# A change to a kernel

A Trainium2 kernel in Tile. Each change is traced through the code before it is run; then its result is given, and at the end why.

## The inputs

From the reference program:

~~~python
D_MODEL = 1024
BATCH = 1
SEQ = 256
DEPTH = 2
GRID_W = 64
CTX_LEN = 256
EPS = 1e-6
F32 = jnp.float32
D_MIX = D_MODEL
N_MIXERS = 4
D_GROUP = D_MIX // N_MIXERS
HY_ORDER = 2
HY_HEADS = 4
HY_SHORT = 3
HY_EMB = 33
HY_BANDS = (HY_EMB - 1) // 2
HY_FFN = 64
HY_TARGET = 1e-2
HY_FAST_PCT = 0.3
HY_SLOW_PCT = 1.5
GM_CHUNK = 128
GM_HEADS = 4
CV_WIDTH = 31
CV_GROUPS = 4
MLA_HEADS = 4
MLA_NOPE = 64
MLA_ROPE = 32
MLA_V = 64
MLA_Q_RANK = 192
MLA_KV_RANK = 128
ROPE_BASE = 10000.0
ATTN_BLOCK = 128
N_EXPERTS = 16
N_EXPERT_GROUPS = 4
EXPERTS_PER_GROUP = N_EXPERTS // N_EXPERT_GROUPS
TOP_K = 2
GROUP_SCORE_TOPK = 2
D_EXPERT = 512
HY_COLS = (HY_ORDER + 1) * D_GROUP
GM_COLS = 2 * D_GROUP
CV_COLS = 2 * D_GROUP
MQ_COLS = MLA_Q_RANK
MKV_COLS = MLA_KV_RANK + MLA_ROPE
HY_OFF = 0
GM_OFF = HY_OFF + HY_COLS
CV_OFF = GM_OFF + GM_COLS
MQ_OFF = CV_OFF + CV_COLS
MKV_OFF = MQ_OFF + MQ_COLS
IN_COLS = MKV_OFF + MKV_COLS
kernel_name = "hybrid_hymba_flow_block"
~~~

The reference program's inputs, by name, type and shape:

~~~text
x: float32 [1, 256, 1024]
c: float32 [1, 1024]
ctx: float32 [1, 256, 1024]
c_ctx: float32 [1024]
ada_w: float32 [2, 1024, 6144]
ada_b: float32 [2, 6144]
norm1_g: float32 [2, 1024]
norm2_g: float32 [2, 1024]
w_in: float32 [2, 1024, 2144]
hy_short_w: float32 [2, 3, 768]
hy_short_b: float32 [2, 768]
hy_f_w1: float32 [2, 33, 64]
hy_f_b1: float32 [2, 64]
hy_f_freq: float32 [2, 64]
hy_f_w2: float32 [2, 64, 64]
hy_f_b2: float32 [2, 64]
hy_f_w3: float32 [2, 64, 1024]
hy_bias: float32 [2, 2, 256]
gm_ln_g: float32 [2, 256]
gm_ln_b: float32 [2, 256]
gm_ws: float32 [2, 4, 128, 128]
gm_bs: float32 [2, 4, 128]
cv_dw_w: float32 [2, 31, 256]
cv_dw_b: float32 [2, 256]
cv_ln_g: float32 [2, 256]
cv_ln_b: float32 [2, 256]
mla_qa_norm: float32 [2, 192]
w_uq: float32 [2, 192, 384]
mla_kva_norm: float32 [2, 128]
w_ukv: float32 [2, 128, 512]
mix_norm_g: float32 [2, 1024]
w_out: float32 [2, 1024, 1024]
w_router: float32 [1024, 16]
router_bias: float32 [16]
exp_w_gate: float32 [2, 16, 1024, 512]
exp_w_up: float32 [2, 16, 1024, 512]
exp_w_down: float32 [2, 16, 512, 1024]
final_norm_g: float32 [1024]
~~~

## The kernel

This version passes the check below. Parts that the changes do not touch are left out, as marked.

~~~python
import math
from contextlib import ExitStack
import numpy as np
import concourse.bass as bass
import concourse.tile as tile
from concourse import mybir
from concourse._compat import with_exitstack
F32 = mybir.dt.float32
F32R = mybir.dt.float32r
I32 = mybir.dt.int32
AF = mybir.ActivationFunctionType
OP = mybir.AluOpType
# ... lines 13 to 16 left out
D = 1024
# ... lines 18 to 22 left out
ARING = 3
WIDE, MOST = (3, 5), (1, 99)
BANKS = {"tp": 1, "md": 1, "pj": 2, "sc": 2, "ob": 2}
# ... lines 26 to 29 left out
BLK = 64
# ... lines 31 to 40 left out
    at, out = 0, {}
# ... lines 42 to 45 left out
CONST, NCONST = _offsets([
    ("ident", 128), ("ones", 128), ("sel", 2), ("sel8", 8), ("df", 1024),
# ... lines 48 to 59 left out
MISC, NMISC = _offsets([("ct", 256), ("n1g", 16), ("n2g", 16), ("adab", 192), ("wr", 256), ("rb", 16)])
PIECES = [['ckv', 'mix', 'cq0', 'cva0', 'cvb0', 'hv0', 'hx0', 'hx1', 'cva1', 'cvb1', 'hx2', 'hx3', 'gmu0', 'hv1', 'gmu1', 'gv0', 'gv1'], ['ckv', 'mix', 'cva0', 'cvb0', 'cq0', 'hv0', 'cva1', 'cvb1', 'hv1', 'hx2', 'hx3', 'hx0', 'hx1', 'gv0', 'gv1', 'gmu0', 'gmu1']]
RANKS = [(7, 2, 6, 1, 3, 4, 3, 8), (4, 4, 2, 1, 2, 6, 2, 8)]
TURNS = [4 * (p % 4) + 3 - p // 4 for p in range(NE)]
class Loom:
    def __init__(self):
        self.t, self.tasks, self.events, self.spent = 0.0, [], {}, 0.0
    def add(self, gen, rank):
        self.tasks.append([rank, len(self.tasks), gen, self.t, None])
    def fire(self, name, delay=0.0):
        self.events[name] = self.t + self.spent + delay
# ... lines 71 to 99 left out
def hybrid_block_kernel(ctx: ExitStack, tc: tile.TileContext, xin, const, fconst, par, fpar, misc, fng,
                        ada, win, wout, exps, out, dump=None, upto=99):
    nc = tc.nc
    P = 128
    kc = ctx.enter_context(tc.tile_pool(name="kc", bufs=1))
    ring = ctx.enter_context(tc.tile_pool(name="ring", bufs=1))
    psp = ctx.enter_context(tc.tile_pool(name="psp", bufs=1, space=PSUM))
    drp = ctx.enter_context(tc.tile_pool(name="drp", bufs=1, space=DRAM))
    def right(name, bufs=1):
        return tc.tile_pool(name=name, bufs=bufs, side="right")
    def bank(tag="tp"):
        return psp.tile([P, 512], F32, name="b_" + tag, tag=tag, bufs=BANKS[tag])
    class Ring:
        def __init__(self, pool, size, tag=None):
            self.pool, self.size, self.tag, self.users, self.tiles = pool, size, tag, [], []
        def next(self, n, again):
# ... lines 116 to 121 left out
            else:
                self.tiles.append(self.pool.tile([P, CH], F32, name="w", tag=self.tag, bufs=self.size))
            return self.tiles[-1]
    class Stream:
# ... lines 126 to 131 left out
        def pump(self, most=1 << 30):
            while self.emitted < len(self.plan) and most:
# ... lines 134 to 136 left out
                for n, r in enumerate(self.rings if kind == "exp" else self.rings[:1]):
# ... lines 138 to 149 left out
        def take(self, *spec):
            assert self.plan[self.taken] == spec, (self.plan[self.taken], spec)
            self.taken += 1
            return self.held.pop(self.taken - 1)
        def done(self, n=1, skip=0):
            held = [i for i in range(self.taken) if i not in self.released]
            self.released.update(held[skip:skip + n])
            del self.loads[:]
            self.pump()
# ... lines 159 to 161 left out
    def source(kind, l, a):
        if kind == "ada":
            return ada[l * 24 + a]
        if kind == "win":
            return win[l, :, a * CH:min((a + 1) * CH, 17 * D)]
# ... lines 167 to 170 left out
    mods = Stream(Ring(ring, ARING, "m"))
    ada_first = [v * 4 + i for i in range(4) for v in (0, 1)]
    mods.plan = [("ada", 0, a) for a in ada_first + list(range(8, 24))] + [("ada", 1, a) for a in range(24)]
# ... lines 174 to 176 left out
    loom = Loom()
    def mm(out_, lhsT, rhs, beside=1, **kw):
        n = 1
        for d in rhs.shape[1:]:
            n *= d
        cols = lhsT.shape[1]
        tiles = (4 if cols <= 32 else 2 if cols <= 64 else 1) if "tile_position" in kw else 1
        if lhsT.dtype == F32:
            loom.spent += max(n * 4 / 2400.0, 0.21) / max(tiles, beside)
        else:
            loom.spent += max(n / 2400.0, 0.06)
        nc.tensor.matmul(out_, lhsT=lhsT, rhs=rhs, **kw)
    def transpose(out_, in_, idn):
        loom.spent += 0.215
        nc.tensor.transpose(out_, in_, idn)
    def open_wide(l, size):
        pool = ctx_wide.enter_context(tc.tile_pool(name=f"wide{l}", bufs=size))
# ... lines 194 to 206 left out
        at, n = CONST[name]
        return cst[:, at + a:at + (n if b is None else b)]
    def MS(name, a=0, b=None):
        at, n = MISC[name]
        return msc[:, at + a:at + (n if b is None else b)]
    ident = C("ident")
    ones = C("ones")
    mT = [kc.tile([P, 6, 8, 2], F32, name=f"mT{l}") for l in range(2)]
# ... lines 215 to 217 left out
    def inv_sqrt(pool, src, n, tag):
        r = tag if pool is None else pool.tile([P] + list(src.shape[1:]), F32, name=tag)
        nc.vector.tensor_scalar(r, src, 1.0 / n, EPS, op0=OP.mult, op1=OP.add)
        nc.gpsimd.tensor_tensor(r, r, half.to_broadcast(list(r.shape)) if len(r.shape) == 2 else
                                half[:, None, :].to_broadcast(list(r.shape)), op=OP.pow)
# ... lines 223 to 230 left out
    rowp = ctx.enter_context(tc.tile_pool(name="rowp", bufs=2))
    rp = ctx.enter_context(tc.tile_pool(name="rp", bufs=1))
    def mod_cols(l, a, tag="md"):
        v, i = divmod(a, 4)
        w = mods.take("ada", l, a)
        b = bank(tag)
        for k in range(8):
            g = k % 4
            mm(b[32 * g:32 * g + 32, :L], lhsT=sT[:, k, :], rhs=w[:, k * L:(k + 1) * L],
               start=(k < 4), stop=(k >= 4), tile_position=(0, 32 * g))
        mods.done()
        r = rowp.tile([P, L], F32, name="rows")
        if tag == "md":
# ... lines 244 to 248 left out
        for q in range(2):
            mm(b[:, 2 * q:2 * q + 2], lhsT=r[:, q * P:(q + 1) * P], rhs=C("sel"), start=True, stop=True)
        at = l * 96 + a * 4
        nc.vector.tensor_tensor(mT[l][:, v, 2 * i:2 * i + 2].rearrange("p q c -> p (q c)"), b[:, :4],
                                MS("adab", at, at + 4), op=OP.add)
    def mod_first():
        for a, t in zip(ada_first, T_ADA):
            yield ("at", t)
            yield from mod_cols(0, a)
            loom.fire(f"mod{a}", 0.5)
    def mod_wide(l, v, tag="md", wait=4.0):
        b = bank(tag)
        for i in range(4):
            w = mods.take("ada", l, 4 * v + i)
            for k in range(2):
                for g in range(4):
                    at = k * D + g * L
                    mm(b[32 * g:32 * g + 32, :L], lhsT=sT[:, 2 * i + k, :], rhs=w[:, at:at + L],
                       start=(i == 0 and k == 0), stop=(i == 3 and k == 1), tile_position=(0, 32 * g))
            mods.done()
            yield wait if i < 3 else 1.2
        r = rowp.tile([P, L], F32, name="rows")
        if tag == "md":
            nc.vector.tensor_copy(r, b[:, :L])
        else:
            nc.scalar.activation(r, b[:, :L], AF.Copy)
        yield 1.2
        b = bank(tag)
        for q in range(2):
            mm(b[:, 8 * q:8 * q + 8], lhsT=r[:, q * P:(q + 1) * P], rhs=C("sel8"), start=True, stop=True)
        at = l * 96 + v * 16
        nc.vector.tensor_tensor(mT[l][:, v].rearrange("p (g q) c -> p q g c", q=2),
# ... lines 281 to 292 stand in the diff
            nc.tensor.matmul(b[:, q * P:(q + 1) * P], lhsT=v[:, 4 * h + q, c:c + 1].to_broadcast([P, P]), rhs=ident,
                             start=True, stop=True)
        return b
    hbuf = drp.tile([512, D], F32, name="hbuf")
    kbuf = drp.tile([P, 5, 512], F32, name="kbuf")
    sums = drp.tile([1280, 512], F32, name="sums")
    xres, norms = {}, []
    fcs = {}
    def spectra(l, slot, KS):
        fs, w3 = fcs[f"fs{l}"], fcs[f"w3{l}"]
        def sine(src, b0):
            a = slot("sna")
            n = a[:64, L:]
            a = a[:64, :L]
            nc.vector.tensor_scalar(a, src, fs[:64, b0:b0 + 1], fs[:64, 0:1], op0=OP.add, op1=OP.mult)
            nc.vector.tensor_scalar(n, a, 1.0 / (2.0 * math.pi), MAGIC, op0=OP.mult, op1=OP.add)
            nc.vector.tensor_scalar(n, n, -MAGIC, None, op0=OP.add)
            nc.vector.scalar_tensor_tensor(a, n, -TWO_PI_HI, a, op0=OP.mult, op1=OP.add)
            nc.vector.scalar_tensor_tensor(a, n, -TWO_PI_LO, a, op0=OP.mult, op1=OP.add)
# ... lines 312 to 315 left out
        mm(b[:64, :L], lhsT=fs[:33, 3:67], rhs=fcs["fs0"][:33, L:2 * L], start=True, stop=True)
# ... lines 317 to 319 left out
        mm(b[:64, :L], lhsT=fs[:64, 67:131], rhs=h1, start=True, stop=True)
# ... lines 321 to 326 left out
        for o in range(2):
            for tt in range(2):
                b = bank("sc")
                mm(b, lhsT=h2[:, tt * P:(tt + 1) * P], rhs=w3[:64, o * 512:(o + 1) * 512], start=True, stop=True)
                k = slot("kk").rearrange("p (d c) -> p d c", d=2)
                nc.vector.tensor_tensor(k, b.rearrange("p (d c) -> p d c", d=2),
                                        fcs["fc"][:, 512 + tt * L:512 + (tt + 1) * L][:, None, :].to_broadcast([P, 2, L]),
# ... lines 334 to 346 left out
        for o in range(2):
            for j in range(2):
                mm(nb[:, 2 * o + j:2 * o + j + 1], lhsT=ka[2 * o][:, j * P:(j + 1) * P], rhs=ones[:, 0:1],
# ... lines 350 to 354 left out
        for j in range(4):
            mm(b[:, j * P:(j + 1) * P], lhsT=rn4[:, j:j + 1].to_broadcast([P, P]), rhs=ident, start=True, stop=True)
# ... lines 357 to 359 left out
        def spectrum(i, mat, src):
            b = bank("sc")
            for tt in range(2):
                mm(b, lhsT=mat(tt), rhs=src[tt].rearrange("p o c -> p (o c)"), start=(tt == 0), stop=(tt == 1))
# ... lines 364 to 377 left out
        loom.fire(f"spec{l}", 1.0)
    def mix(l):
        T = 4 if l == 0 else 2
        N = T * P
        S = N // L
        hp = late_ctx.enter_context(right(f"hp{l}"))
        wp = late_ctx.enter_context(right(f"wp{l}", 2))
        with ExitStack() as vctx:
            pp = vctx.enter_context(right(f"pp{l}"))
            sl = vctx.enter_context(right(f"sl{l}", SLOTS[l]))
            sm = vctx.enter_context(right(f"sm{l}", 3))
# ... lines 389 to 398 left out
            loom.events.clear()
            if l == 0:
                for t in range(4):
                    xres[t] = xp.tile([P, D], F32, name=f"x{t}")
                fs = [slot("fs") for _ in range(2)]
                w3 = wp.tile([P, 2, D], F32, name="w3", tag="ws")
                w3 = [w3[:, 0], w3[:, 1]]
                fc = wp.tile([P, 2, D], F32, name="fc", tag="ws")[:, 0]
# ... lines 407 to 415 left out
                mods.pump(1)
# ... lines 417 to 419 left out
                mods.pump(1)
# ... lines 421 to 423 left out
                mods.pump(1)
                q.dma_start(xres[2], xin[2])
                q.dma_start(xres[3], xin[3])
                mods.pump()
                nc.scalar.activation(sT.rearrange("p k m -> p (k m)"), MS("ct"), AF.Silu)
                loom.add(mod_first(), 0)
                loom.add(spectra(0, slot, KS), 1)
                loom.add(spectra(1, slot, [slot("KT") for _ in range(5)]), 2)
# ... lines 432 to 440 left out
                loom.add(late_loads(), 0)
            else:
# ... lines 443 to 446 left out
                nc.sync.dma_start(cst[:, at:at + 3 * D], const[:, at:at + 3 * D])
                loom.fire(f"spec{l}")
            hh = hp.tile([P, 8, 512], F32R, name="hh", tag="hh")
            hl = hp.tile([P, 8, 512], F32R, name="hl", tag="hl")
            def norm():
                ss = sm.tile([P, 4, 2], F32, name="ss", bufs=1)
                for t in range(4):
# ... lines 454 to 458 left out
                    else:
                        for h in range(2):
                            nc.scalar.activation(slot("junk"), src[h], AF.Square, accum_out=ss[:, t, h:h + 1])
                        s1 = sm.tile([P, 1], F32, name="s1")
                        nc.vector.tensor_add(s1, ss[:, t, 0:1], ss[:, t, 1:2])
                        r = inv_sqrt(sm, s1, D, "r1")
# ... lines 465 to 473 left out
                aT = sm.tile([P, 8, 2], F32, name="aT", bufs=1)
                for i in range(4):
# ... lines 476 to 486 left out
                    nc.vector.scalar_tensor_tensor(
                        aT[:, 2 * i:2 * i + 2], mT[l][:, 1, 2 * i:2 * i + 2], 1.0,
                        MS("n1g", l * 8 + 2 * i, l * 8 + 2 * i + 2)[:, :, None].to_broadcast([P, 2, 2]),
                        op0=OP.add, op1=OP.mult)
                    for c in range(2):
                        b = bs_[c]
                        h32 = slot("h32")
                        for e in range(2):
                            dt = 2 * i + e
                            es = slice(e * L, (e + 1) * L)
                            sc_, bi_ = aT[:, dt, c:c + 1], mT[l][:, 0, dt, c:c + 1]
# ... lines 498 to 504 left out
                    loom.fire(f"h{i}", 2.0)
                    yield 1.5 if l == 0 else 0.0
                loom.fire("h", 1.5)
# ... lines 508 to 510 left out
            def split(src, n=D):
                ws = wp.tile([P, 2, D], F32R, name="ws", tag="ws")
# ... lines 513 to 516 left out
            def mm3(dst, lhs, rhs, first, last, shared=False):
                for i, (a, b_) in enumerate(((0, 0), (1, 0), (0, 1))):
                    mm(dst, lhsT=lhs[a], rhs=rhs[b_], start=first and i == 0, stop=last and i == 2,
                       skip_group_check=shared)
            def tok_inv(groups, n, tag):
                b = bank()
                width = 0
                for g, parts in enumerate(groups):
# ... lines 525 to 530 left out
                    for t in range(width // P):
                        at = g * 4 + t
                        for i, sq in enumerate(sqs):
                            mm(b[:, at:at + 1], lhsT=sq[:, t * P:(t + 1) * P],
                               rhs=ones[:sq.shape[0], 0:1], start=(i == 0), stop=(i == len(sqs) - 1))
                v = b[:, :4 * len(groups)].rearrange("p (g t) -> p g t", t=4)[:, :, :width // P]
                r = inv_sqrt(sm, v, n, tag)
                yield 2.2
                return r
            def tok_bcast(r, g, width):
                b = bank()
                for t in range(width // P):
                    mm(b[:, t * P:(t + 1) * P], lhsT=r[:, g, t:t + 1].to_broadcast([P, P]), rhs=ident,
# ... lines 544 to 568 left out
            def gate_a(i):
                def f(b):
                    gl = sm.tile([P, S, L + 30], F32, name="gl", bufs=2)
# ... lines 572 to 576 left out
            def gate_b(i):
                def f(b):
# ... lines 579 to 588 left out
                    loom.fire(f"gate{i}", 2.0)
                return f
            def taps(i):
# ... lines 592 to 598 left out
                loom.fire(f"cvb{i}", 1.0)
# ... lines 600 to 613 left out
            def products():
# ... lines 615 to 617 left out
                for j, name in enumerate(PIECES[l]):
                    if j % 2 == 0:
                        w = main.take("win", l, j // 2)
                    wh, wl = split(w[:, (j % 2) * D:(j % 2 + 1) * D])
                    if j % 2 or j == len(PIECES[l]) - 1:
                        main.done()
                    if name in use:
# ... lines 625 to 634 left out
                        if delay is not None:
                            loom.fire(name, delay)
                    else:
# ... lines 638 to 649 left out
                        loom.fire(name, 0.5)
                    yield 0.0
                loom.fire("hfree")
            ya = []
            def attention():
# ... lines 655 to 657 left out
                rk_ = yield from tok_inv([[(ckv, P, 512)]], 128, "rk")
                b = bank()
                mm(b, lhsT=C("rep")[64:], rhs=kt[64:], start=True, stop=True)
# ... lines 661 to 665 left out
                for m in range(2):
                    b = bank()
                    mm(b, lhsT=R("ukv", m * P, (m + 1) * P), rhs=ckv, start=True, stop=True)
# ... lines 669 to 673 left out
                for m in range(2):
                    b = bank()
                    for t in range(2):
                        tt = 2 * m + t
                        mm(b[:, t * L:(t + 1) * L], lhsT=ckv[:, tt * P:(tt + 1) * P], rhs=R("ukv", L, 2 * L),
# ... lines 679 to 683 left out
                rq_ = yield from tok_inv([[(cq0, P, N), (mixs, 64, N)]], 192, "rq")
# ... lines 685 to 690 left out
                def qproj(m, n):
                    b = bank()
                    mm(b[:, :n], lhsT=R("uq", m * P, (m + 1) * P), rhs=cq0[:, :n], start=True, stop=False)
                    mm(b[:, :n], lhsT=R("uq", 512 + m * P, 512 + (m + 1) * P)[:64], rhs=mixs[:64, :n],
# ... lines 695 to 713 left out
                def scores(s, m, qt):
# ... lines 715 to 718 left out
                    for j in range(2):
                        r = slice(64 * j, 64 * j + 64)
                        mm(bs_[j][:, :nk], lhsT=qn[m][r, q0:q0 + P], rhs=kn[m][r, k0:], start=True, stop=False, beside=2)
                    for j in range(2):
                        r = slice(64 * m + 32 * j, 64 * m + 32 * j + 32)
                        mm(bs_[j][:, :nk], lhsT=qr[r, q0:q0 + P], rhs=krp[r, k0:], start=False, stop=True,
                           tile_position=(64 * m + 32 * j, 0), beside=2)
                    mx = sm.tile([P, 2, 3], F32, name="mx", bufs=4)
# ... lines 727 to 746 left out
                def weighted(s, m, qt, pTs):
                    q0, n = s * L + qt * P, 4 - 2 * s
                    for k in range(n):
                        kk = 2 * s + k
                        for j in range(2):
                            mm(ob[m][64 * j:64 * j + 64, q0:q0 + P],
# ... lines 753 to 755 left out
                jobs = [(s, m, qt) for s in range(S) for m in range(2) for qt in range(2)]
                soft = scores(*jobs[0])
                for i, job in enumerate(jobs):
# ... lines 759 to 772 left out
                yield from group(3, ya)
            cur = []
            def hyena():
# ... lines 776 to 778 left out
                for o in range(2):
                    u = []
                    for tt in range(2):
                        b = bank()
                        for s in range(S):
# ... lines 784 to 791 left out
                    def KB(i):
                        return KS[i][:, o * L:(o + 1) * L][:, None, :].to_broadcast([P, S, L])
                    for m in range(2):
                        U = []
                        for f in (m, 2 + m):
                            b = bank("sc")
                            for tt in range(2):
                                mm(b[:, :N], lhsT=C("df", tt * 512 + f * P, tt * 512 + (f + 1) * P),
# ... lines 800 to 815 left out
                    for i in range(2):
                        b = bank("sc")
                        for s in range(S):
                            for j, m in enumerate((0, 2, 1, 3)):
                                mm(b[:, s * L:(s + 1) * L], lhsT=Y[m][:, s * L + i * P:s * L + (i + 1) * P],
# ... lines 821 to 827 left out
                yield from group(0, cur)
            def conv_out(i):
# ... lines 830 to 832 left out
                mm(b[:, :N], lhsT=C("gblk"), rhs=a, start=True, stop=True)
# ... lines 834 to 838 left out
                for t in range(T):
                    mm(b[:, 2 * t:2 * t + 2], lhsT=sq[:, t * P:(t + 1) * P], rhs=C("gsel"), start=True, stop=True)
                r = inv_sqrt(sm, b[:, :2 * T], 64.0, "rc")
                rx = slot("rx").rearrange("p (t g c) -> p t g c", g=2, c=64)[:, :T]
                nc.gpsimd.tensor_copy(rx, r.rearrange("p (t g) -> p t g", g=2)[:, :, :, None]
                                      .to_broadcast([P, T, 2, 64]))
                yield 4.0
                b = bank()
                for t in range(T):
                    mm(b[:, t * P:(t + 1) * P], lhsT=rx[:, t].rearrange("p g c -> p (g c)"), rhs=ident,
# ... lines 849 to 852 left out
                loom.fire(f"cv{i}")
            def conv_norm():
                yield "cv0"
                yield "cv1"
                yield from group(2, [cacc[0], cacc[1]])
            def spatial():
                yield "gv1"
                vn = []
                for m in range(T // 2):
                    v2 = slot("vn")
                    nc.scalar.activation(v2, vb[m], AF.Gelu_apprx_tanh)
                    for t in range(2):
                        v = v2[:, t * L:(t + 1) * L]
                        st = sm.tile([P, 6], F32, name="st")
                        nc.vector.bn_stats(st, v)
                        mv = sm.tile([P, 2], F32, name="mv")
                        nc.vector.bn_aggr(mv, st)
                        r = inv_sqrt(sm, mv[:, 1:2], 1.0, "rv")
# ... lines 871 to 878 left out
                for t in range(T):
                    for h in range(4):
                        mm(gs[h // 2][64 * (h % 2):64 * (h % 2) + 64, t * P:(t + 1) * P],
                           lhsT=vn[t // 2][:, (t % 2) * L + h * 64:(t % 2) * L + (h + 1) * 64],
                           rhs=R("ws", h * P, (h + 1) * P), start=True, stop=True, tile_position=(0, 64 * (h % 2)))
                for i in range(2):
                    s = slot("gsb")
                    nc.vector.tensor_tensor(seg(s[:, :N], P), seg(gs[i][:, :N], P),
                                            R("bs", i * P, (i + 1) * P)[:, None, :].to_broadcast([P, T, P]), op=OP.add)
                    nc.vector.tensor_mul(gu[i][:, :N], gu[i][:, :N], s[:, :N])
                yield 2.5
                yield from group(1, [gu[0], gu[1]])
            ys32 = {}
            def group(g, ys):
                r = yield from tok_inv([[(y, P, N) for y in ys]], L, "ry")
                b = tok_bcast(r, 0, N)
                for i in range(2):
                    if dump is not None:
                        dump(f"raw{l}_{g}_{i}", ys[i][:, :N])
                    y = slot("y32")
                    nc.vector.scalar_tensor_tensor(y[:, :N], ys[i][:, :N], R("mixg", 2 * g + i, 2 * g + i + 1), b[:, :N],
                                                   op0=OP.mult, op1=OP.mult)
                    ys32[2 * g + i] = y
                yield 1.5
            loom.add(norm(), 0)
            if upto > 1:
                rank = RANKS[l]
                loom.add(attention(), rank[0])
                loom.add(hyena(), rank[1])
                loom.add(spatial(), rank[2])
                for i in range(2):
                    loom.add(taps(i), rank[3])
                    loom.add(conv_out(i), rank[4])
# ... lines 912 to 917 stand in the diff
            with tc.manual_schedule(engines={ET.PE}):
                loom.run()
            if upto <= 1:
                vctx.close()
                return
            if l == 0:
                yh = hp.tile([P, 8, 512], F32R, name="yh", tag="hh")
                yl = hp.tile([P, 8, 512], F32R, name="yl", tag="hl")
            else:
                y2 = hp.tile([P, 16, N], F32R, name="y2", tag="hh")
                yh, yl = y2[:, :8], y2[:, 8:]
            for k in ORDER:
                y = ys32[k]
                nc.scalar.activation(yh[:, k, :N], y[:, :N], AF.Copy)
                nc.vector.tensor_tensor(yl[:, k, :N], y[:, :N], yh[:, k, :N].bitcast(F32), op=OP.subtract)
            vctx.close()
            hx = hf = None
            if l:
                hp2 = ctx_wide.enter_context(tc.tile_pool(name="hx", bufs=1))
                hx = [hp2.tile([P, T, D], F32R, name=n) for n in ("hxh", "hxl")]
# ... lines 938 to 950 left out
            if l == 0:
                hx = wide.tile([P, 2, CH], F32, name="hold", bufs=1)
            with tc.manual_schedule(engines={ET.PE, ET.Pool}):
                return project(l, T, S, yh, yl, split, mm3, hx, hf, hp, spare)
    def four_onehots(dst, pd, g):
        for t in range(dst.shape[1]):
            nc.vector.tensor_tensor(dst[:, t], C("iota")[:, None, :BLK].to_broadcast([P, 4, BLK]),
                                    pd[:, t].rearrange("p (i r) -> p i r", r=4)[:, :, 3 - g:4 - g].to_broadcast([P, 4, BLK]),
                                    op=OP.is_equal)
    def four_fetch(dst, hx, oh, parts):
        T = oh.shape[1]
        for q in parts:
            b = bank("ob")
            for k in range(2):
                at = (2 * q + k) * P
                for i in range(2 * T):
                    nc.tensor.matmul(b[:, k * 256:(k + 1) * 256], lhsT=hx[i % 2][:, i // 2, at:at + P],
                                     rhs=oh[:, i // 2].rearrange("p i s -> p (i s)"), start=(i == 0), stop=(i == 2 * T - 1))
            copy(dst[q // 2][:, q % 2 * 2:q % 2 * 2 + 2].rearrange("p k i s -> p (k i s)"), b)
    def project(l, T, S, yh, yl, split, mm3, hx, hf, hp, spare):
        N = T * P
        V = nc.vector
# ... lines 973 to 980 stand in the diff
            sw = sb.tile([P, S, 16], F32, name="sw")
            b = bank()
            for c in range(S):
                V.tensor_tensor(wra[:, c], wr, ar[:, :, c:c + 1].to_broadcast([P, 8, 32]), op=OP.mult)
                for k in range(8):
                    nc.tensor.matmul(b[:, c * 16:(c + 1) * 16], lhsT=mT[l][:, 3, k, c:c + 1].to_broadcast([P, P]),
                                     rhs=wr[:, k, :16], start=(k == 0), stop=(k == 7))
            V.tensor_copy(sw.rearrange("p c e -> p (c e)"), b[:, :16 * S])
            a2, s2 = [[hx[:, i, c * D:(c + 1) * D] if l == 0 else xres[2 + i] for c in range(S)] for i in range(2)]
            ssq = sb.tile([P, T, 4], F32, name="ssq")
            lg = bank("md")
            if hf is None:
                hf = sb.tile([P, T, D], F32, name="hf")
            def remaining():
                yield from mod_wide(1, 5, "pj")
                main.rings.append(Ring(ring, ARING, "m"))
                main.pump()
            late_mods = remaining() if l == 0 else iter(())
# ... lines 999 to 1001 left out
            def residual(q, bs_, g1):
                qs = slice(q * L, (q + 1) * L)
                for t in range(T):
                    o = sb.tile([P, L], F32, name="o", bufs=2)
# ... lines 1006 to 1011 left out
            def turned(k):
# ... lines 1013 to 1015 left out
                hk = sb.tile([P, N], F32, name="hk", tag="hk", bufs=2)
# ... lines 1017 to 1023 left out
            def logits(k, hk):
                g = 32 * (k % 4)
                for c in range(S):
                    cs = slice(c * L, (c + 1) * L)
                    nc.tensor.matmul(lg[g:g + 32, cs], lhsT=wra[:, c, k, :], rhs=hk[:, cs],
                                     start=(k < 4 and c == 0), stop=(k >= 4 and c == S - 1), tile_position=(0, g),
# ... lines 1030 to 1033 left out
            for q in range(4):
                w = main.take("wout", l, q)
                hks = []
                bs_ = [bank(("pj", "sc")[q % 2]) for _ in range(T // 2)]
                g1 = sb.tile([P, S, L], F32, name="g1", bufs=2)
                b = bank()
                for c in range(S):
                    for j in range(2):
                        at = c * L + j * P
                        nc.tensor.matmul(b[:, at:at + P], lhsT=mT[l][:, 2, 2 * q + j, c:c + 1].to_broadcast([P, P]),
                                         rhs=ident, start=True, stop=True)
                copy(g1.rearrange("p c d -> p (c d)"), b[:, :S * L])
                pieces = {kh: split(w[:, kh * D:(kh + 1) * D]) for kh in ((0, 1) if q else (1, 0))}
# ... lines 1047 to 1049 left out
                for j, kk in enumerate(range(8) if q else ORDER):
# ... lines 1051 to 1062 left out
                main.done()
                if q < 2:
                    for c in range(S):
                        copy(a2[c][:, q * 512:(q + 1) * 512], bcast(ar, q, c))
                        copy(s2[c][:, q * 512:(q + 1) * 512], bcast(mT[l][:, 3], q, c))
# ... lines 1068 to 1080 left out
            r2 = inv_sqrt(sb, ss, D, "r2")
            for j in range(2):
                logits(6 + j, hks[j])
            lgs = sb.tile([P, N], F32, name="lgs", tag="hk", bufs=2)
# ... lines 1085 to 1109 left out
            V.tensor_tensor(sel, sc, MS("rb")[:, None, :].to_broadcast([P, T, 16]), op=OP.add)
            q4 = sel.rearrange("p t (g e) -> p (t g) e", e=4)
            above, tied = rt("above", 64), rt("tied", 64)
            for dst, op in ((above, OP.is_gt), (tied, OP.is_equal)):
                V.tensor_tensor(dst.rearrange("p t (g i j) -> p (t g) i j", i=4, j=4),
                                q4[:, :, None, :].to_broadcast([P, 4 * T, 4, 4]),
                                q4[:, :, :, None].to_broadcast([P, 4 * T, 4, 4]), op=op)
            V.tensor_tensor(tied.rearrange("p t (g m) -> p (t g) m", m=16), tied.rearrange("p t (g m) -> p (t g) m", m=16),
                            C("low")[:, None, :].to_broadcast([P, 4 * T, 16]), op=OP.mult)
            V.tensor_tensor(above, above, tied, op=OP.add)
            rank, top, gs = rt("rank", 16), rt("top", 16), rt("gs", 4)
            V.tensor_reduce(rank.rearrange("p t e -> p (t e)"), above.rearrange("p t (m j) -> p (t m) j", j=4),
                            axis=AX.X, op=OP.add)
            V.scalar_tensor_tensor(top, rank, 2.0, sel, op0=OP.is_lt, op1=OP.mult)
# ... lines 1124 to 1127 left out
            V.tensor_tensor(mg, gs, red.to_broadcast([P, T, 4]), op=OP.is_equal)
            V.tensor_tensor(mg, mg, C("wg")[:, None, :].to_broadcast([P, T, 4]), op=OP.mult)
            V.tensor_reduce(red, mg, axis=AX.X, op=OP.max)
            V.tensor_tensor(mg, mg, red.to_broadcast([P, T, 4]), op=OP.is_equal)
            oh = [rt("oh1", 16), rt("oh2", 16)]
            M = rt("M", 16)
            for dst, at, op in ((M, 2.0, OP.is_lt), (oh[0], 0.0, OP.is_equal), (oh[1], 1.0, OP.is_equal)):
                V.scalar_tensor_tensor(dst.rearrange("p t (g e) -> p (t g) e", e=4),
                                       rank.rearrange("p t (g e) -> p (t g) e", e=4), at,
                                       mg.rearrange("p t g -> p (t g)")[:, :, None].to_broadcast([P, 4 * T, 4]),
# ... lines 1138 to 1141 left out
            for d in range(1, T):
                nc.tensor.matmul(b[:, d * 16:T * 16], lhsT=ones, rhs=Mf[:, :(T - d) * 16], start=False,
                                 stop=(d == T - 1))
            pd, pos = rt("pd", 16, pool=rp), rt("pos", 16)
# ... lines 1146 to 1156 left out
            else:
                bf = bank("sc")
                for t in range(T):
                    oh0 = sb.tile([P, BLK], F32, name="oh0", bufs=3)
# ... lines 1161 to 1170 left out
            V.tensor_tensor(gw, gw, red.to_broadcast([P, T, 2]), op=OP.mult)
            rk = []
            tid = C("tid")[:, :T]
            for k in range(2):
                r = rt(f"rk{k}", 2 - l, 16, pool=rp)
                V.tensor_tensor(r[:, :, 0], oh[k], gw[:, :, k:k + 1].to_broadcast([P, T, 16]), op=OP.mult)
                if l == 0:
                    nc.gpsimd.tensor_tensor(r[:, :, 1], oh[k], tid[:, :, None].to_broadcast([P, T, 16]), op=OP.mult)
                rk.append(r)
            pk = rt("pk", 2, pool=rp)
# ... lines 1181 to 1185 left out
            else:
                g = sb.tile([P, 512], F32, name="g0", tag="hk", bufs=2)
# ... lines 1188 to 1190 left out
            for t in range(T):
                for k in range(2):
                    q = sb.tile([P, P], F32, name="q1h", tag="q1h", bufs=4)
# ... lines 1194 to 1196 left out
            idx = rp.tile([P, 17], I32, name="idx", tag="idx")
# ... lines 1198 to 1200 left out
            gc = rp.tile([P, 2, 16], F32, name="gc", tag="gc")
            V.tensor_copy(gc[BLK:, 0], b[:BLK, :16])
            V.tensor_copy(gc[BLK:, 1], b[BLK:, :16])
            h0 = None
            if l == 0:
                h0 = rp.tile([P, 8, BLK], F32, name="h0", tag="h0")
                for j in range(2):
# ... lines 1208 to 1211 left out
                    copy(h0[:, 4 * j:4 * j + 4].rearrange("p k s -> p (k s)"), b[:, :4 * BLK])
            b2 = bank()
            for t in range(T):
                nc.tensor.matmul(b2[:, :16], lhsT=ones, rhs=M[:, t], start=(t == 0), stop=(t == T - 1))
            cnt = rp.tile([P, 16], I32, name="cnt", tag="cnt")
# ... lines 1217 to 1221 left out
        return dict(cnt=cnt, idx=idx, gc=gc, pd=pd, pk=pk, rk=rk, hx=hx, h0=h0, hp=hp)
# ... lines 1223 to 1226 left out
    sT = kc.tile([P, 8, 32], F32, name="sT")
    xp = ctx.enter_context(tc.tile_pool(name="xp", bufs=1))
    def moe(l, cnt, idx, gc, pd, pk, rk, hx, h0, hp):
        T = 4 if l == 0 else 2
        N = T * P
        S = N // L
        V = nc.vector
        with ExitStack() as mctx:
            ep = mctx.enter_context(right(f"ep{l}"))
            ew = mctx.enter_context(right(f"ew{l}", 2))
            if l == 0:
                G = [ep.tile([P, D], F32, name=f"G{i}") for i in range(2)]
                HE = [ep.tile([P, 8, P], F32, name=f"HE{i}") for i in range(2)]
                X = ep.tile([P, D], F32, name="X")
                AM = [X[:, :512], X[:, 512:], h0.rearrange("p k s -> p (k s)")]
                at = CONST["df"][0]
                ACC = [cst[:, at + D * t:at + D * (t + 1)] for t in range(3)] + [ep.tile([P, D], F32, name="acc")]
# ... lines 1244 to 1247 left out
            OT = [ew.tile([P, N], F32R, name=f"ohT{i}", bufs=1) for i in range(2 + l)]
            ST = [[ew.tile([P, 512], F32R, name=f"st{i}{h}", bufs=1) for h in range(2)] for i in range(2 * l)]
            if l == 0:
# ... lines 1251 to 1255 left out
                for o in OT:
                    nc.scalar.activation(o.rearrange("p (a b) -> p a b", b=P), C("iota")[:, None, :].to_broadcast([P, 4, P]),
                                         AF.Copy, scale=0.0)
            pdT = ew.tile([16, N], F32R, name="pdT", bufs=1)
            pick = ew.tile([16, 16], F32R, name="pick", bufs=1)
# ... lines 1261 to 1304 left out
            def gates():
                b = bank("ob")
                for h in range(2):
                    for q in range(4):
                        nc.tensor.matmul(b[64 * h:64 * h + 64, q * P:(q + 1) * P],
                                         lhsT=mT[l][:, 5, 4 * h + q, 0:1].to_broadcast([P, 64]), rhs=ident,
                                         start=True, stop=True, tile_position=(0, 64 * h))
                V.tensor_copy(g2f, b)
            def onehot(e, cols, off=None, name=None, into=None):
                qs = []
                for t in range(T):
                    q = into[t] if into else ew.tile([P, cols.shape[1]], F32R, name=f"{name}{t}", bufs=1)
# ... lines 1317 to 1324 left out
            def fetch(oh):
                h = rp.tile([P, 8, BLK], F32, name="hO", tag="h0")
# ... lines 1327 to 1335 left out
            def turn(g, s0, n, part=None, h=None, tag="ob", b=None):
                if h is None:
                    h = rp.tile([P, 8, n], F32, name="hO", tag="h0")
# ... lines 1339 to 1349 left out
            def mm_in(w, h, s0=0, tag="pj", between=None, b=None, ks=range(8)):
                b = bank(tag) if b is None else b
                for k in ks:
                    if between:
                        between(k)
                    for j in range(2):
                        at = (k % 2) * D + j * 512
# ... lines 1357 to 1371 left out
            def mm_out(w, aT, b=None, between=None):
                b = bank("ob") if b is None else b
                for f in range(4):
                    if between:
                        between(f)
                    for j in range(2):
                        at = (f % 2) * D + j * 512
# ... lines 1379 to 1381 left out
            def where(e, o, slot, tag="tp", b=None):
                b = bank(tag) if b is None else b
                nc.tensor.matmul(b[:, :N], lhsT=pick[:, e:e + 1].to_broadcast([16, P]), rhs=pdT, start=True, stop=True)
# ... lines 1385 to 1395 left out
            def add(*blocks, only=None, last=False, banks=None):
                for t in range(T) if only is None else only:
                    for h in range(2):
                        cs = slice(h * 512, (h + 1) * 512)
                        b = banks[h] if banks else bank("ob")
                        for i, (st, ohT) in enumerate(blocks):
                            nc.tensor.matmul(b, lhsT=ohT[:, t * P:(t + 1) * P], rhs=st[h],
                                             start=(i == 0), stop=(i == len(blocks) - 1))
                        if last:
                            pool = h and t < T - 1
                            y = AM[2] if pool and t % 2 == 0 else HE[1].rearrange("p k s -> p (k s)")[:, cs]
                            V.tensor_mul(y, b, g2[t // 2][:, cs])
                            (nc.gpsimd if pool else V).tensor_tensor(xres[t][:, cs], xres[t][:, cs], y, op=OP.add)
                        else:
                            y = xres[t] if l else ACC[t]
                            V.tensor_tensor(y[:, cs], b, y[:, cs], op=OP.add)
            def block(e, w, h, gate, slot, a, aT, st, o, last=False, row=None):
                if row is None:
                    where(e, o, slot)
                b = mm_out(w, spin(act(mm_in(w, h, tag="md" if l else "tp"), gate, a), aT), bank("ob"))
# ... lines 1416 to 1419 left out
            def overflow(e, w, cv, start, *temp, last=False, into=None):
                off = ew.tile([P, 1], F32, name="off", tag="off")
                V.memset(off, float(start))
                def another():
                    b = bank()
                    for t in range(T):
                        for k in range(2):
                            q = ew.tile([P, P], F32, name="q1h", tag="q1h", bufs=1 if l else 4)
# ... lines 1428 to 1432 left out
                    at = ew.tile([P, 1], F32, name="at", tag="at")
# ... lines 1434 to 1436 left out
                    else:
# ... lines 1438 to 1440 left out
                        hh = turn(X, 0, BLK, h=h0)
# ... lines 1442 to 1452 left out
            def third():
                p3 = ew.tile([P, 4, 2], F32, name="p3", tag="p3", bufs=1)[:, :T]
                V.tensor_scalar(p3, pk, float(-P), None, op0=OP.add)
                b = bank()
                for t in range(T):
                    for k in range(2):
                        yield
                        q = ew.tile([P, P], F32, name="q1h", tag="q1h", bufs=4)
# ... lines 1461 to 1471 left out
            def turn_0(p, e, cv, w, b0):
# ... lines 1473 to 1477 left out
                if start:
                    more = third()
                    b0 = mm_in(w, h0, between=lambda k: k > 2 and (next(more, None), next(more, None)))
# ... lines 1481 to 1487 left out
                if last:
# ... lines 1489 to 1492 left out
                    for i in range(2):
                        nc.scalar.activation(more[i].rearrange("p (a b) -> p a b", b=P), C("iota")[:, None, :].to_broadcast([P, 4, P]),
# ... lines 1495 to 1500 left out
                if not last:
                    ncv = counted(TURNS[p + 1])
                    nw = [main.take("exp", l, 6 * TURNS[p + 1] + q) for q in range(6)]
# ... lines 1504 to 1521 left out
                def vector(c):
                    if p == NE - 2:
                        for i in range(2):
                            nc.scalar.activation(g2[c][:, i * 512:(i + 1) * 512], bcast(mT[l][:, 5], i, c), AF.Copy)
# ... lines 1526 to 1714 left out
    with tc.tile_pool(name="fin", bufs=2) as fp:
# ... lines 1716 to 1729 left out
        dst, (at, n) = (c, CONST[name]) if name in CONST else (fc, FCONST[name])
# ... lines 1731 to 1807 left out
        at = PAR["qa"][0]
# ... lines 1809 to 1820 left out
        at = PAR["uq"][0]
# ... lines 1822 to 1840 left out
        at, n = MISC[name]
# ... lines 1842 to 1855 left out
    at = {"cq0": 1792, "cva0": 1280, "cva1": 1408, "cvb0": 1536, "cvb1": 1664, "hv0": 512, "hv1": 640,
          "hx0": 0, "hx1": 128, "hx2": 256, "hx3": 384, "gmu0": 768, "gmu1": 896, "ckv": 1984}
# ... lines 1858 to 1867 left out
    for n, at in (("exp_w_gate", 0), ("exp_w_up", 512)):
# ... lines 1869 to 1891 left out
~~~

## The check

Each version is built for the chip and then run in the instruction-level simulator with its race detector on. The run must end, and the outputs must be finite and agree with the reference within bounds. A version can fail by a data race, a semaphore race, a deadlock, NaN or inf, wrong values, a read of memory that it has not written, or a refusal by the build. The simulator fills memory that was never written with NaN and refuses most reads of bytes that still belong to an earlier tile. Tile gives a tile its slot at its first write; tiles of one tag take their slots in the order in which the code first writes them, while other ready work may be reordered; a deadlock over slots is found when the kernel is built.

## Change 1, to the kernel above

~~~diff
--- before.py
+++ after.py
@@ -281,12 +281,38 @@
                                 b[:, :16].rearrange("p (q g c) -> p q g c", q=2, g=4),
                                 MS("adab", at, at + 16).rearrange("p (g q c) -> p q g c", g=4, q=2), op=OP.add)
         yield wait
+    def mod_summed(v, pool, wait=6.0):
+        acc = [pool.tile([P, 512], F32, name="macd", bufs=1), rp.tile([P, 512], F32, name="mace", tag="h0")]
+        for i in range(4):
+            w = mods.take("ada", 1, 4 * v + i)
+            for k in range(2):
+                by = sT[:, 2 * i + k, 0:1]
+                for j, a in enumerate(acc):
+                    x = w[:, k * D + j * 512:k * D + (j + 1) * 512]
+                    if i == 0 and k == 0:
+                        nc.vector.tensor_scalar(a, x, by, None, op0=OP.mult)
+                    else:
+                        nc.vector.scalar_tensor_tensor(a, x, by, a, op0=OP.mult, op1=OP.add)
+            mods.done()
+            yield wait
+        b = bank("md")
+        for k in range(8):
+            mm(b[:, k:k + 1], lhsT=acc[k // 4][:, k % 4 * P:(k % 4 + 1) * P], rhs=ones[:, 0:1], start=True, stop=True)
+        at = 96 + v * 16
+        nc.vector.tensor_tensor(mT[1][:, v, :, 0], b[:, :8],
+                                MS("adab", at, at + 16).rearrange("p (k c) -> p k c", c=2)[:, :, 0], op=OP.add)
+        yield 1.0
     def mod_rest():
         yield "h"
         for v in (2, 3, 4, 5):
             yield from mod_wide(0, v)
-        for v in range(5):
+        for v in range(2):
             yield from mod_wide(1, v)
+        loom.fire("mods0")
+    def mod_next(pool):
+        yield "mods0"
+        for v in (2, 3, 4):
+            yield from mod_summed(v, pool)
     def bcast(v, h, c):
         b = bank("ob")
         for q in range(4):
@@ -912,6 +938,7 @@
                 loom.add(conv_norm(), rank[5])
                 if l == 0:
                     loom.add(mod_rest(), rank[6])
+                    loom.add(mod_next(sm), rank[6])
                 loom.add(products(), rank[7])
             with tc.manual_schedule(engines=MANUAL):
                 loom.run("h")
@@ -973,8 +1000,8 @@
         with ExitStack() as pctx:
             sb = pctx.enter_context(right(f"sb{l}"))
             ar = sb.tile([P, 8, 2], F32, name="ar")
-            V.scalar_tensor_tensor(ar, mT[l][:, 4], 1.0,
-                                   MS("n2g", l * 8, l * 8 + 8)[:, :, None].to_broadcast([P, 8, 2]),
+            V.scalar_tensor_tensor(ar[:, :, :S], mT[l][:, 4, :, :S], 1.0,
+                                   MS("n2g", l * 8, l * 8 + 8)[:, :, None].to_broadcast([P, 8, S]),
                                    op0=OP.add, op1=OP.mult)
             wr = MS("wr").rearrange("p (k e) -> p k e", e=32)
             wra = sb.tile([P, S, 8, 32], F32, name="wra")
~~~

### Trace

1. The hunks in order.
   - Hunk 1a adds `mod_summed(v, pool, wait=6.0)`. It touches two fp32 `[P, 512]` accumulators (`macd` in the passed pool with `bufs=1`, `mace` in `rp` under tag `h0`), the `mods` ring tiles, `sT` column 0, one `md` bank columns 0 to 7, and `mT[1][:, v, :, 0]`.
   - Hunk 1b cuts `mod_rest` to layer 1 v = 0, 1, fires `mods0`, and adds `mod_next(pool)` for v = 2, 3, 4.
   - Hunk 2 adds the task `mod_next(sm)` in layer 0 at `rank[6]`.
   - Hunk 3 narrows the `ar` computation in `project` to `:S` on the last axis.

2. Do the takes still match the plan? `take` asserts `self.plan[self.taken] == spec`, and the plan ends with `("ada", 1, a) for a in range(24)`. `mod_rest` takes layer 0 chunks 8 to 23, then layer 1 chunks 0 to 7. `mod_next` takes 4*2+0 = 8 first, 4*3+1 = 13 in the middle, and 4*4+3 = 19 last. `remaining()` then takes 20 to 23 through `mod_wide(1, 5, "pj")`. `mod_next` cannot start early: its first yield is `"mods0"`, fired after the last `mod_wide(1, 1)`. The name is fired once, and `loom.events.clear()` comes before the tasks are added. The loop of `Loom.run` is left out, but `loom.run()` without a name must already finish `mod_rest` before `remaining()` takes chunk 20. The count closes.

3. Is the algebra the same as in `mod_wide`? There, chunk `4 * v + i` holds contraction slices 2i and 2i+1, with slice k at `k * D`, and group g reads columns `g * L` onward. L is 256, since four groups span D = 1024. The output index is `(g q)`, so dt = 2g + q stands for columns 128*dt to 128*dt + 127.
   - In `mod_summed`, i = 0, k = 0 writes `acc[0] = w[:, 0:512] * sT[:, 0, 0]` and `acc[1]` from 512:1024.
   - i = 0, k = 1 adds `w[:, 1024:1536]` and `w[:, 1536:2048]` with `sT[:, 1, 0]`. i = 3, k = 1 adds slice 7.
   - The matmul for k = 5 uses `acc[1][:, 128:256]` against `ones[:, 0:1]`, summing the 128 partitions into `b[:, 5]`. That is columns 640 to 767, dt = 5.
   All eight slices and all eight column blocks are covered once.

4. Is column 0 of `sT` the c = 0 condition? `sel` and `sel8` do the picking in the old path, and their contents are left out, as are those of `ct`. The 32 columns of `sT` land on rows 32g to 32g+31, and `sel8` has eight columns in `g c` order; the natural reading is row 32g + c. Nothing printed contradicts it, but no printed line proves it. This remains a small open risk of wrong values.

5. Bias: `at = 96 + v * 16` equals `l * 96 + v * 16` for l = 1. The old view is `(g q c)`, the new `(k c)` with c = 0; both put dt at offset 2*dt. For v = 4 the end is 176, inside 192. The three operands of the add are all `[P, 8]`, only `b` is in PSUM, and the output is fp32 SBUF.

6. Are the new operands legal? `tensor_scalar` takes a `[P, 1]` fp32 pointer and `None`; the Trainium skill's VectorE page allows a per-partition scalar operand at its own dtype. `scalar_tensor_tensor(a, x, by, a, ...)` reads `a` and writes the same elements; it has two tensor inputs, so the two-port split that breaks overlapping single-source copies does not apply. All operands start at partition 0, so the differing-quadrant hang does not arise. The back-to-back read-after-write on `a` needs a wait, and Tile traces that dependency from the accesses.

7. Is any accumulator byte read before it is written? The `tensor_scalar` at i = 0, k = 0 writes all 512 columns of each accumulator; every later read follows. `sT` was filled by the Silu activation before the loom runs.

8. PSUM: eight single matmuls with `start=True, stop=True` go to one bank, columns 0 to 7. The Trainium skill's PSUM page says `first_mm` clears bits over the bank and not data, so earlier columns keep their finished values. No group is open across another's start. The `md` tag has one bank; `mod_rest` is finished by then, and bank use here has no yield between the first matmul and the add. `lg = bank("md")` comes after the loom.

9. Can the single slots deadlock? `macd` is first written for v = 2, last read by that v's matmuls, and only then does v = 3 write a new tile. `mace` does the same under `h0`, and the next tile of that tag is `h0 = rp.tile([P, 8, BLK], ...)` in `project`, after the loom. Each release stands earlier in the code than the write needing it. In the second phase only `ET.PE` is manual. The PE matmuls wait on VectorE, which waits on ring DMAs, which wait on readers of earlier chunks: all backward in code order, so no cycle forms.

10. Ring reuse: the readers of `w` are now VectorE instructions instead of matmuls. `mods.done()` follows all four updates of a chunk, and the next load into that slot is emitted after them, so the write-after-read is traced. The internals of `Ring.next` are left out, but the visible interface names no engine.

11. Who reads `mT[1][:, v, :, 1]` for v = 2, 3, 4, now never written?
    - v = 2: `mT[l][:, 2, 2 * q + j, c:c + 1]` with `c in range(S)`.
    - v = 3: `mT[l][:, 3, k, c:c + 1]` and `bcast(mT[l][:, 3], q, c)`, both with `c in range(S)`.
    - v = 4: the `ar` line, which read both columns before and now reads `:S`.
    Layer 1 has T = 2, N = 256, S = 1, so only c = 0 is read. The two-column reader `aT` uses v = 1, and `sc_, bi_` uses v = 0 and 1, both still written by `mod_wide`. v = 5 is still written by `remaining()`.

12. Does narrowing `ar` leave a reader of column 1? `wra[:, c]` reads `ar[:, :, c:c + 1]` and `bcast(ar, q, c)` one column, with c below S. For l = 0, S = 2 and the instruction is unchanged. For l = 1 the shapes are `[P, 8, 1]` on all sides. Hidden parts of `project` could read more, but no printed line does.

13. Space: `mace` is 512 * 4 = 2048 B, equal to 8 * 64 * 4 for `h0`, so that tag does not grow. `macd` adds 2048 B to `sm0` once, through `bufs=1`. The total cannot be formed from the printed lines.

14. Weighing: no printed line yields a certain fault. What remains is the unseen space total, the contents of `sel8` and `ct`, and hidden readers. The riskiest new access is the layer 1 read of `mT[1][:, 4]`, whose second column is now unwritten; `mT[l][:, 4, :, :S]` closes it. The forecast is a pass.

Verdict before the run: it passes the check (chance of passing: 85 in 100).

### Result

The version passed the check. It also gave the right result on a Trainium2 chip.

## Why change 1 passed

A near version read memory that it had not written, or went out of bounds:

~~~text
RuntimeError: Attempt to read data for sbuf tensor mT1_69 (id: 9) accessed memory that's partially uninitialized
~~~

From that version to this one:

~~~diff
--- before.py
+++ after.py
@@ -1001,6 +1001,6 @@
             sb = pctx.enter_context(right(f"sb{l}"))
             ar = sb.tile([P, 8, 2], F32, name="ar")
-            V.scalar_tensor_tensor(ar, mT[l][:, 4], 1.0,
-                                   MS("n2g", l * 8, l * 8 + 8)[:, :, None].to_broadcast([P, 8, 2]),
+            V.scalar_tensor_tensor(ar[:, :, :S], mT[l][:, 4, :, :S], 1.0,
+                                   MS("n2g", l * 8, l * 8 + 8)[:, :, None].to_broadcast([P, 8, S]),
                                    op0=OP.add, op1=OP.mult)
             wr = MS("wr").rearrange("p (k e) -> p k e", e=32)
~~~

`mod_summed` fills only column 0 of the layer 1 vectors for v = 2, 3 and 4: its one write to them is `mT[1][:, v, :, 0]`, where `mod_wide` wrote both columns. The easiest place to break was therefore a reader that still takes both columns. The printed one is the `ar` line in `project`, which in the near version read `mT[l][:, 4]`, all 8 x 2 values per partition. For l = 1 half of those were never written.

The near version's message names a tensor `mT1_69` as "partially uninitialized"; the only differing lines are the `ar` statement, so that read is the one it refuses. With `mT[l][:, 4, :, :S]`, T = 2, N = 256 and L = 256 give S = 1, and only the written column is read. The destination `ar[:, :, :S]` and the broadcast `[P, 8, S]` shrink alike, and the printed readers of `ar` take `c` in `range(S)` only. The other narrowed vectors, v = 2 and 3, are read in print at `c:c + 1` with `c` in `range(S)`, or through `bcast(mT[l][:, 3], q, c)`. Layer 0 has S = 2 and is unchanged.

The rule, that unwritten bytes may as a rule not be read, comes from the check and the message.

The trace in hindsight. Step 11 decided it: it listed the readers of the unwritten second column and found that only the `ar` line had read both; step 12 followed the narrowed `ar` to its readers. The recounted figures hold: chunks 8, 13 and 19, then 20 to 23 for `remaining()`; 512 * 4 = 2048 B against 8 * 64 * 4 = 2048 B for `h0`; bias end 96 + 64 + 16 = 176 of 192. Step 4 rested on the contents of `sel8` and `ct`, which are left out; step 10 on the hidden body of `Ring.next`; step 2 partly on the hidden body of `Loom.run`; step 13 formed no total. The result settles these doubts for this version: values agree, the space fits, and no race or deadlock was reported.

To carry over. When a producer is changed to write only some columns of a shared tensor, check every reader for whole-tensor slices, even where the extra columns' results are never used, and count which columns each layer's loop bounds reach.
